# A change to a kernel

A Trainium2 kernel in raw Bass. Each change is traced through the code before it is run; then its result is given, and at the end why.

## The inputs

From the reference program:

~~~python
D_MODEL = 1024
BATCH = 1
SEQ = 512
DEPTH = 2
DEC_BATCH = 8
DEC_SEQ = 1
PAST_LEN = 2048
PAGE_SIZE = 128
N_MIXERS = 2
NSA_HEADS = 16
NSA_KV_HEADS = 4
HEAD_DIM = 64
NSA_GROUP = NSA_HEADS // NSA_KV_HEADS
NSA_Q = NSA_HEADS * HEAD_DIM
NSA_KV = NSA_KV_HEADS * HEAD_DIM
NSA_IN = NSA_Q + 6 * NSA_KV + 3 * NSA_HEADS
BLOCK = 64
TOP_BLOCKS = 16
N_LOCAL_BLOCKS = 2
WINDOW = 512
QUERY_BLOCK = 16
FORCE_SCORE = 1e4
HGRN_HEADS = 8
HGRN_DK = D_MODEL // HGRN_HEADS
HGRN_DV = D_MODEL // HGRN_HEADS
HGRN_CHUNK = 64
N_BUCKETS = 32
MAX_DISTANCE = 1024
D_FF = ((8 * D_MODEL + 3 * 256 - 1) // (3 * 256)) * 256
N_NSA = (DEPTH + 1) // 2
N_HGRN = DEPTH // 2
kernel_name = "nsa_hgrn2_hybrid_step"
_drawn_inputs = setup_inputs
def setup_inputs(seed: int = 0) -> dict:
    key = jax.random.key(seed)
    ks = jax.random.split(key, 24)
    n_pages = PAST_LEN // PAGE_SIZE
    n_used = DEC_BATCH * n_pages
    pool = n_used + (n_used + 3) // 4
    win_buf = min(WINDOW, PAST_LEN)
    nrm = jax.random.normal
    f32 = jnp.float32
    page_table = jax.random.permutation(ks[0], pool)[:n_used].reshape(DEC_BATCH, n_pages).astype(jnp.int32)
    return {
        "x_prompt": nrm(ks[1], (BATCH, SEQ, D_MODEL), f32),
        "x_sample": nrm(ks[2], (DEC_BATCH, DEC_SEQ, D_MODEL), f32),
        "cache_cmp_kv": nrm(ks[3], (N_NSA, pool, PAGE_SIZE, 2, NSA_KV_HEADS, HEAD_DIM), f32),
        "cache_slc_kv": nrm(ks[4], (N_NSA, pool, PAGE_SIZE, 2, NSA_KV_HEADS, HEAD_DIM), f32),
        "state_win_kv": nrm(ks[5], (N_NSA, DEC_BATCH, win_buf, 2, NSA_KV_HEADS, HEAD_DIM), f32),
        "state_hgrn": 0.5 * nrm(ks[6], (N_HGRN, DEC_BATCH, HGRN_HEADS, HGRN_DK, HGRN_DV), f32),
        "page_table": page_table,
        "norm_w": 1.0 + 0.05 * nrm(ks[7], (DEPTH, 4, D_MODEL), f32),
        "nsa_w_in": nrm(ks[8], (N_NSA, D_MODEL, NSA_IN), f32) * D_MODEL ** -0.5,
        "nsa_w_out": nrm(ks[9], (N_NSA, NSA_Q, D_MODEL), f32) * NSA_Q ** -0.5,
        "nsa_cmp_pe": 0.1 * nrm(ks[10], (N_NSA, 2, BLOCK, HEAD_DIM), f32),
        "nsa_cmp_w1": nrm(ks[11], (N_NSA, 2, BLOCK * HEAD_DIM, HEAD_DIM), f32) * (BLOCK * HEAD_DIM) ** -0.5,
        "nsa_cmp_w2": nrm(ks[12], (N_NSA, 2, HEAD_DIM, HEAD_DIM), f32) * HEAD_DIM ** -0.5,
        "rel_bias": 0.5 * nrm(ks[13], (N_BUCKETS, NSA_HEADS), f32),
        "hgrn_w_in": nrm(ks[14], (N_HGRN, D_MODEL, 4 * D_MODEL), f32) * D_MODEL ** -0.5,
        "hgrn_w_out": nrm(ks[15], (N_HGRN, D_MODEL, D_MODEL), f32) * D_MODEL ** -0.5,
        "hgrn_norm_w": 1.0 + 0.05 * nrm(ks[16], (N_HGRN, HGRN_DV), f32),
        "hgrn_lb_logits": nrm(ks[17], (DEPTH, HGRN_HEADS * HGRN_DK), f32),
        "ffn_w_gu": nrm(ks[18], (DEPTH, D_MODEL, 2 * D_FF), f32) * D_MODEL ** -0.5,
        "ffn_w_down": nrm(ks[19], (DEPTH, D_FF, D_MODEL), f32) * D_FF ** -0.5,
    }
def setup_inputs(seed=0):
    import zlib
    import numpy as np
    out = dict(_drawn_inputs(seed))
    spreads = {}
    factors = {}
    for name, (base, spread) in spreads.items():
        noise = np.random.default_rng([zlib.crc32(name.encode()), seed]).standard_normal(out[name].shape)
        drawn = base * np.exp(spread * noise) if base else spread * noise
        out[name] = __import__('jax').numpy.asarray(drawn.astype(out[name].dtype))
    for name, factor in factors.items():
        out[name] = (out[name] * factor).astype(out[name].dtype)
    return out
~~~

## The kernel

This version passes the check below. Parts that the changes do not touch are left out, as marked.

~~~python
from contextlib import ExitStack
import numpy as np
import concourse.bass as bass
from concourse import mybir
F32 = mybir.dt.float32
F32R = mybir.dt.float32r
I32 = mybir.dt.int32
ALU = mybir.AluOpType
ACT = mybir.ActivationFunctionType
AX = mybir.AxisListType.X
P = 128
D_MODEL = 1024
KC = D_MODEL // P
SEQ = 512
NB = 8
T = SEQ + NB
TH = T // 2
TILES = SEQ // P
PAST = 2048
PAGES = PAST // P
POOL = 160
HEADS, KVH, HD = 16, 4, 64
GP = KVH // 2
REP = HEADS // KVH
BLOCK = 64
NBLK = PAST // BLOCK
PBLK = SEQ // BLOCK
# ... lines 28 to 32 left out
HH = 8
NSA_UNITS = 21
# ... lines 35 to 38 left out
Q_U, CK_U, CV_U, SK_U, SV_U, WK_U, WV_U, GATE_U = 0, 8, 10, 12, 14, 16, 18, 20
RING = 4
# ... lines 41 to 43 left out
class Seq:
    def __init__(self, eng, sem, base=0):
        self.eng, self.sem, self.base, self.n = eng, sem, base, 0
# ... lines 47 to 50 left out
    def wait(self, n=None):
        self.eng.wait_ge(self.sem, self.base + (self.n if n is None else n))
    def link(self, ins):
        self(ins)
        self.wait()
class Core:
    def __init__(self, nc, ctx):
        self.nc = nc
        sb = lambda n, s, d=F32: ctx.enter_context(nc.sbuf_tensor(n, s, d))
        sem = lambda n: ctx.enter_context(nc.semaphore(n))
        self.X = sb("X", [P, KC, T])
        self.rstd = sb("rstd", [P, T])
        self.ring = sb("ring", [P, RING, SUBK * P])
        self.nw = sb("nw", [P, 2, 4, KC])
        self.ident = sb("ident", [P, P])
        self.ones = sb("ones", [P, P])
        self.loaded = [sem(f"weights_loaded{s}") for s in range(RING)]
# ... lines 68 to 80 left out
def load_pages(eng, c, dst, src, first, count, loaded):
    def one(x):
        page = eng.value_load(c.pages[0:1, bass.ds(x + first, 1)], min_val=0, max_val=POOL - 1)
        eng.dma_start(dst[:, bass.ds(x, 1), :].rearrange("p o n -> p (o n)"),
                      src[bass.ds(page, 1)].rearrange("o p n -> p (o n)")).then_inc(loaded, 16)
    if count < 8:
        for x in range(count):
            one(x)
    else:
        with eng.Fori(0, count // 4) as i:
            for x in range(4):
                one(i * 4 + x)
def linear(c, name, w, n_units, subs, kcs, src, evac, nxt, scale=None, beside=None, norm=None):
# ... lines 94 to 99 left out
    with ExitStack() as ctx:
# ... lines 101 to 108 left out
        post, ssq, y, sq = norm or (None, None, None, None)
        means = (norm is not None) + (post is not None)
        if norm is not None:
            summed, inverse, rooted, scaled, squared, added, own_done = [nc.alloc_semaphore(f"{name}_{n}") for n in
# ... lines 113 to 115 left out
        def rounds(eng, cut, first_done=None, tail=None):
# ... lines 117 to 164 left out
        def _(act):
# ... lines 166 to 169 left out
            def cut_source():
                if post is not None:
                    root(1)
                for k in range(kcs):
# ... lines 174 to 177 left out
                    if norm is not None:
                        if k >= 2:
                            act.wait_ge(added, k - 1)
                        act.activation(sq[:, k % 2, :], src[:, k, :], ACT.Square).then_inc(squared, 1)
# ... lines 182 to 186 left out
        def _(dve):
            def cut(i, s):
                dve.wait_ge(c.loaded[s], i * 16 + 16 * base_load[s])
# ... lines 190 to 244 left out
        def _(pe):
# ... lines 246 to 268 left out
            def add_squares(k):
                pe.wait_ge(squared, k + 1)
                token_sums(ps[2], sq[:, k % 2, :], k == 0, k == kcs - 1).then_inc(added, 1)
# ... lines 272 to 289 left out
def evac_scaled(c, dst, per=RING):
    def evac(eng, ps, j, i, ready):
        if eng is not c.nc.vector or j is None:
            return
        ready(eng, j, i)
        if isinstance(i, int):
            eng.tensor_tensor(pairs(dst[:, i * per + j, :]), ps[j][:, :, 0:TH], pairs(c.rstd[:, :]), ALU.mult)\
               .then_inc(c.psum_free[j], 1)
        else:
            eng.tensor_tensor(dst[:, bass.ds(i * per + j, 1), :].rearrange("p o (h t) -> p (o h) t", h=2),
                              ps[j][:, :, 0:TH], pairs(c.rstd[:, :]), ALU.mult).then_inc(c.psum_free[j], 1)
    return evac
def evac_swiglu(c, Hh, Hl, a_t, g_t, sems):
    a_act, made, used = sems
    base_free = list(c.freed)
    def evac(eng, ps, j, i, ready):
        if j is None:
            if eng is c.nc.gpsimd:
                for m in range(2):
                    eng.sem_inc(used[m], 1)
# ... lines 310 to 316 left out
        if eng is c.nc.scalar and not is_g:
            eng.wait_ge(c.psum_free[j], i + (base_free[j] + 1))
            eng.activation(a_t[:, m, :], a_t[:, m, :], ACT.Silu).then_inc(a_act[m], 1)
        if eng is c.nc.gpsimd and is_g:
# ... lines 321 to 324 left out
            at = i * 4 + 2 * m
            eng.tensor_tensor(hi, a_t[:, m, :], g_t[:, m, :], ALU.mult).then_inc(made, 1)
            eng.wait_ge(made, at + 1)
            eng.tensor_tensor(g_t[:, m, :], a_t[:, m, :], g_t[:, m, :], ALU.mult).then_inc(made, 1)
            eng.wait_ge(made, at + 2)
# ... lines 330 to 332 left out
def evac_squares(c, dst, sq, ssq, sems, per):
    squared, added = sems
    base_free = list(c.freed)
    def evac(eng, ps, j, i, ready):
# ... lines 337 to 340 left out
        if eng is c.nc.scalar:
# ... lines 342 to 344 left out
            eng.activation(out, ps[j][:, :, 0:TH], ACT.Copy).then_inc(c.psum_free[j], 1)
        if eng is c.nc.vector:
# ... lines 347 to 350 left out
            eng.tensor_tensor(sq[:, :], v, v, ALU.mult).then_inc(squared, 1)
            eng.wait_ge(squared, i * per + (j + 1))
            eng.tensor_tensor(ssq[:, :], ssq[:, :], sq[:, :], ALU.add).then_inc(added, 1)
    return evac
def norm_step(c, name, ssq, post, out=None):
    nc = c.nc
    with ExitStack() as ctx:
        sem = lambda n: nc.alloc_semaphore(f"{name}_{n}")
        summed, inverse, rooted, own_done, scaled, saved = [sem(n) for n in
# ... lines 360 to 365 left out
        def _(sp):
            if out is not None:
                for k in range(KC):
                    sp.wait_ge(x_new[k % 2], k // 2 + 1)
                    sp.dma_start(out[:, k, :], c.X[:, k, :]).then_inc(saved, 16)
                sp.wait_ge(saved, 16 * KC)
# ... lines 372 to 381 left out
        def _(pool):
            for k in range(1, KC, 2):
                pool.wait_ge(scaled, k + 1)
                pool.tensor_tensor(c.X[:, k, :], c.X[:, k, :], y[:, 1, :], ALU.add).then_inc(x_new[1], 1)
                pool.wait_ge(x_new[1], k // 2 + 1)
        @block.vector
        def _(dve):
            own = Seq(dve, own_done)
            dve.wait_ge(summed, 1)
            own.link(dve.tensor_scalar(pairs(c.rstd[:, :]), ps[:, :, 0:TH], 1.0 / D_MODEL, EPS, ALU.mult, ALU.add))
            dve.reciprocal(c.rstd[:, :], c.rstd[:, :]).then_inc(inverse, 1)
            dve.wait_ge(rooted, 1)
            for k in range(KC):
                if k >= 3 and k % 2:
                    dve.wait_ge(x_new[1], k // 2)
                dve.scalar_tensor_tensor(y[:, k % 2, :], post[0][:, k, :], post[1][:, k:k + 1], c.rstd[:, :],
                                         ALU.mult, ALU.mult).then_inc(scaled, 1)
                if k % 2 == 0:
                    dve.wait_ge(scaled, k + 1)
                    dve.tensor_tensor(c.X[:, k, :], c.X[:, k, :], y[:, 0, :], ALU.add).then_inc(x_new[0], 1)
                    dve.wait_ge(x_new[0], k // 2 + 1)
PAGES_A_CHUNK = 32
def compress(c, HT, d, rows, first_in, kcT, kcBD, vcS, v_rep):
# ... lines 405 to 543 stand in the diff
        sem = lambda n: nc.alloc_semaphore(f"set_{n}")
        sb = lambda n, s: ctx.enter_context(nc.sbuf_tensor(f"set_{n}", s, F32))
        oh = sb("onehot", [N_BUCKETS + 1, 2, 1024])
        R = sb("bias_row", [16, 1024])
        sg = sb("gates", [48, T])
        ps = [ctx.enter_context(nc.psum_tensor(f"set_ps{j}", [P, 512], F32)) for j in range(6)]
        loaded, scaled, gated, row_ready, row_out = [sem(n) for n in
            ("loaded", "q_scaled", "gates", "bias_row", "bias_row_out")]
        made, moved, gate_out = sem("psum_ready"), sem("psum_moved"), sem("gates_out")
        bias_part = sem("block_bias_parts")
        block = ctx.enter_context(nc.Block())
        @block.sync
        def _(sp):
            sp.dma_start(oh[:, :, :], d["onehot_rows"]).then_inc(loaded, 16)
            sp.dma_start(tabs[:, :], d["tabs"]).then_inc(loaded, 16)
            sp.wait_ge(gated, 1)
            sp.dma_start(d["gate_scratch"], sg[:, SEQ:T]).then_inc(gate_out, 16)
            sp.wait_ge(moved, 2)
            sp.dma_start(d["bias_scratch"], R[:, :]).then_inc(row_out, 16)
            sp.wait_ge(row_out, 16)
            sp.dma_start(d["bias_skew"], bass.AP(d["bias_scratch"].tensor, 0, [[0, P], [1024, HEADS], [1, SKEW]]))\
# ... lines 565 to 567 left out
        def _(pe):
            pe.wait_ge(loaded, 32)
# ... lines 570 to 572 left out
            for x in range(PBLK + 2 * (TILES - 1)):
                at = BLOCK * (2 * (TILES - 1) - x) - (BLOCK - 1) + 511
# ... lines 575 to 583 left out
            for i in range(TILES):
                b = ps[5] if i % 2 == 0 else ps[0]
                if i == 1:
                    pe.wait_ge(moved, 2)
                if i >= 2:
                    pe.wait_ge(moved, 4 + i)
# ... lines 590 to 596 left out
        def _(dve):
            dve.tensor_scalar(HT[:, 0:8, :], HT[:, 0:8, :], HD ** -0.5, None, ALU.mult).then_inc(scaled, 1)
            for j in range(2):
                dve.wait_ge(made, j + 1)
                dve.tensor_copy(R[:, j * 512:(j + 1) * 512], ps[j][0:16, :]).then_inc(moved, 1)
            dve.wait_ge(made, 3)
            for i in range(TILES):
                x = 2 * (TILES - 1) - 2 * i
                ins = dve.tensor_copy(biasC[:, i], ps[2][:, x * 16:(x + PBLK) * 16].rearrange("p (n h) -> p h n", n=PBLK))
                ins.then_inc(moved if i == TILES - 1 else bias_part, 1)
            dve.wait_ge(made, 4)
            dve.tensor_copy(gT[:, :, :], ps[3][:, 0:192].rearrange("p (i n) -> p i n", i=TILES)).then_inc(moved, 1)
            dve.wait_ge(made, 5)
            dve.tensor_copy(Vnew[:, :], ps[4][0:NB, :]).then_inc(moved, 1)
            for i in range(TILES):
                dve.wait_ge(made, 6 + i)
                dve.tensor_copy(Vtok[:, i, :], (ps[5] if i % 2 == 0 else ps[0])[:, :]).then_inc(moved, 1)
def prompt_compressed(c, HT, d, kcBD, v_rep, T_bias, biasC, gT, Otok, skew_out):
    nc = c.nc
    with ExitStack() as ctx:
        sem = lambda n: nc.alloc_semaphore(f"pc_{n}")
        sb = lambda n, s: ctx.enter_context(nc.sbuf_tensor(f"pc_{n}", s, F32))
        S = sb("scores", [P, TILES * HEADS, PBLK])
# ... lines 620 to 628 left out
        scores, shifted, expd, probs, turned, turned_out, outs, outs_moved, own_done = [sem(n) for n in
# ... lines 630 to 640 left out
        def _(pe):
            for i in range(TILES):
                for u in range(8):
                    at = (i * 8 + u) * 16
# ... lines 645 to 666 left out
        def _(dve):
            own = Seq(dve, own_done)
            dve.wait_ge(mask_in, 16)
            for g2 in range(2):
                dve.tensor_tensor(BDv[:, :, g2, :],
                                  v_rep[:, g2 * HD:(g2 + 1) * HD].unsqueeze(1).broadcast_to([P, 8, HD]),
                                  mask[:, :].rearrange("p (c g) -> p c g", g=2)[:, :, g2].unsqueeze(2)
                                  .broadcast_to([P, 8, HD]), ALU.mult).then_inc(bd_done, 1)
# ... lines 675 to 692 left out
def prompt_attention(c, HT, d, T_bias, Vtok, gT, Otok):
# ... lines 694 to 696 left out
    with ExitStack() as ctx:
        sem = lambda n: nc.alloc_semaphore(f"pa_{n}")
        sb = lambda n, s: ctx.enter_context(nc.sbuf_tensor(f"pa_{n}", s, F32))
# ... lines 700 to 711 left out
        staged, cleared = [sem(f"chunk{s}_staged") for s in range(2)], sem("cleared")
        scored, biased, expd, turned, turned_out, mixed, merged, own_done = [sem(n) for n in
# ... lines 714 to 719 left out
        def _(sp):
            sp.dma_start(d["kv_out"], HT[:, CK_U:GATE_U, :]).then_inc(kv_saved, 16)
            sp.wait_ge(kv_saved, 16)
        @block.gpsimd
        def _(pool):
            pool.wait_ge(cleared, 2)
            with pool.Fori(0, GP) as gp:
                with pool.Fori(0, 2) as rr:
                    for s in range(2):
                        pool.wait_ge(merged, (gp * 4 + rr * 2) + (s + 1))
                        u = gp * REP + rr * 2 + s
                        own = Seq(pool, staged[s], (gp * 2 + rr) * 4)
                        for g2 in range(2):
                            rows = slice(g2 * HD, (g2 + 1) * HD)
# ... lines 734 to 738 left out
        def _(pe):
            with pe.Fori(0, GP) as gp:
                with pe.Fori(0, 2) as rr:
                    it = gp * 2 + rr
                    for n in range(N + 3):
                        if n < N:
                            s, g2, br, i = items[n]
# ... lines 746 to 752 left out
                        if 2 <= n < N + 2:
                            m = n - 2
                            s, g2, br, i = items[m]
# ... lines 756 to 762 left out
                        if n >= 3:
                            m = n - 3
                            s, g2, br, i = items[m]
# ... lines 766 to 768 left out
                            at = (br * 2 + g2) * TILES + i
# ... lines 770 to 789 left out
        def _(dve):
# ... lines 791 to 794 left out
            with dve.Fori(0, GP) as gp:
                with dve.Fori(0, 2) as rr:
# ... lines 797 to 820 left out
                    for n in range(N + 2):
                        if n < N:
                            s, g2, br, i = items[n]
# ... lines 824 to 832 left out
                        if n >= 2:
                            m = n - 2
                            s, g2, br, i = items[m]
# ... lines 836 to 844 left out
def turn_outputs(c, Otok):
    nc = c.nc
    with ExitStack() as ctx:
        ps = [ctx.enter_context(nc.psum_tensor(f"to_ps{j}", [P, 512], F32)) for j in range(2)]
        turned = nc.alloc_semaphore("to_turned")
        moved = nc.alloc_semaphore("to_moved")
# ... lines 851 to 864 left out
def sample_scores(c, HT, d, tabs, kcT, psS, psW, psM, consts):
    nc = c.nc
    PG, SLOTS = 8, 4
    with ExitStack() as ctx:
        sem = lambda n: nc.alloc_semaphore(f"ss_{n}")
        sb = lambda n, s: ctx.enter_context(nc.sbuf_tensor(f"ss_{n}", s, F32))
# ... lines 871 to 874 left out
        loaded, wk_in, patched, out_done, cleared, q_in = [sem(n) for n in
# ... lines 876 to 911 left out
        def _(dve):
# ... lines 913 to 917 left out
            for g2 in range(2):
                rows = slice(g2 * HD, (g2 + 1) * HD)
                for g in range(GP):
                    at = g * 136 + g2
# ... lines 922 to 953 left out
def sample_softmax(c, d, Ps, psS, psW, psM, consts, Vnew, early):
# ... lines 955 to 958 left out
    with ExitStack() as ctx:
        sem = lambda n: nc.alloc_semaphore(f"sx_{n}")
        sb = lambda n, s: ctx.enter_context(nc.sbuf_tensor(f"sx_{n}", s, F32))
# ... lines 962 to 971 left out
        g_in, own_done, shifted, expd, cmp_ready, summed = [sem(n) for n in
# ... lines 973 to 1041 left out
def sample_values(c, d, Ps, vcS, early):
# ... lines 1043 to 1048 left out
    with ExitStack() as ctx:
        sem = lambda n: nc.alloc_semaphore(f"sv_{n}")
        sb = lambda n, s: ctx.enter_context(nc.sbuf_tensor(f"sv_{n}", s, F32))
# ... lines 1052 to 1058 left out
        out_done, turned, moved, mixed, picked = [sem(n) for n in ("win_out", "turned", "moved", "mixed", "picked")]
# ... lines 1060 to 1126 left out
        def _(dve):
# ... lines 1128 to 1138 left out
            for g2 in range(2):
                rows = slice(g2 * HD, (g2 + 1) * HD)
                for g in range(GP):
                    at = g * 8 + g2
                    dve.tensor_copy(c.XW[rows, g * REP:(g + 1) * REP, SEQ:T],
                                    ps_back[rows, :, g, at:at + 7:2].rearrange("p b r -> p r b")).then_inc(picked, 1)
def hgrn_gates(c, HT, d):
    nc = c.nc
    with ExitStack() as ctx:
        sem = lambda n: nc.alloc_semaphore(f"hg_{n}")
        sb = lambda n, s: ctx.enter_context(nc.sbuf_tensor(f"hg_{n}", s, F32))
# ... lines 1150 to 1153 left out
        loaded, shifted, expd, sig, own_done, f_done = [sem(n) for n in
# ... lines 1155 to 1184 left out
def hgrn_prompt(c, HT, d):
# ... lines 1186 to 1193 left out
    with ExitStack() as ctx:
        sem = lambda n: nc.alloc_semaphore(f"hp_{n}")
        sb = lambda n, s, t=F32: ctx.enter_context(nc.sbuf_tensor(f"hp_{n}", s, t))
        two = lambda n: [sb(f"{n}_{x}", [P, SEQ]) for x in range(2)]
# ... lines 1198 to 1202 left out
        A = sb("A", [P, SEQ])
        masks = sb("masks", [P, NF, P], I32)
        S = [sb(f"S{j}", [P, P]) for j in range(2)]
# ... lines 1206 to 1469 left out
def hgrn_sample(c, HT, d):
    nc = c.nc
    with ExitStack() as ctx:
        sem = lambda n: nc.alloc_semaphore(f"hs_{n}")
        sb = lambda n, s: ctx.enter_context(nc.sbuf_tensor(f"hs_{n}", s, F32))
        S0 = sb("state", [P, HH, NB, P])
        rows = sb("rows", [NB, 2, HH, P])
        vm = sb("v_masked", [NB, 2, NB, P])
        K = sb("keys", [P, HH, NB])
        ps_big = ctx.enter_context(nc.psum_tensor("hs_turned", [P, 2 * HH, P], F32))
        ps_k1 = ctx.enter_context(nc.psum_tensor("hs_outer", [P, NB, P], F32))
        ps_o = ctx.enter_context(nc.psum_tensor("hs_o", [P, HH, NB], F32))
        ps_t = ps_big[0:NB].rearrange("p (a h) n -> p a h n", a=2)
        ps_k = [ps_big[:, 0:NB, :], ps_k1[:, :, :]]
        turned, rows_in, masked, scaled, outer, stepped, mixed, picked, keys = [sem(n) for n in
            ("turned", "rows_in", "v_masked", "scaled", "outer", "stepped", "mixed", "picked", "keys")]
        loaded = [sem(f"head{h}_loaded") for h in range(HH)]
# ... lines 1487 to 1489 left out
        def _(sp):
            for h in range(HH):
                sp.dma_start(S0[:, h], d["state_hgrn"][:, h]).then_inc(loaded[h], 16)
# ... lines 1493 to 1497 left out
        def _(pe):
# ... lines 1499 to 1503 left out
            pe.wait_ge(rows_in, 1)
# ... lines 1505 to 1520 left out
        def _(pool):
            pool.wait_ge(rows_in, 1)
# ... lines 1523 to 1529 left out
        def _(dve):
            dve.tensor_scalar(K[:, :, :], HT[:, 8:16, SEQ:T], -1.0, 1.0, ALU.mult, ALU.add).then_inc(keys, 1)
            dve.wait_ge(turned, 1)
            dve.tensor_copy(rows[:, :, :, :], ps_t).then_inc(rows_in, 1)
            for h in range(HH + 1):
                if h < HH:
                    dve.wait_ge(loaded[h], 16)
                    dve.tensor_tensor(S0[:, h], S0[:, h], HT[:, 8 + h, SEQ:T].unsqueeze(2).broadcast_to([P, NB, P]),
                                      ALU.mult).then_inc(scaled, 1)
                if h:
                    dve.wait_ge(scaled, h)
                    dve.wait_ge(outer, h)
                    dve.tensor_tensor(S0[:, h - 1], S0[:, h - 1], ps_k[(h - 1) % 2], ALU.add).then_inc(stepped, 1)
            dve.wait_ge(mixed, 1)
            dve.tensor_copy(c.XW[:, :, SEQ:T], ps_o[:, :, :]).then_inc(picked, 1)
def hgrn_norm(c, HT, sq, onw):
    nc = c.nc
    with ExitStack() as ctx:
        sem = lambda n: nc.alloc_semaphore(f"hn_{n}")
        sb = lambda n, s: ctx.enter_context(nc.sbuf_tensor(f"hn_{n}", s, F32))
# ... lines 1550 to 1554 left out
        squared, summed, mean_in, rooted, own_done, spread_in, gated, normed, consts = [sem(n) for n in
# ... lines 1556 to 1574 left out
        def _(act):
            for h in range(HH):
                act.activation(sq[:, h, :], c.XW[:, h, :], ACT.Square).then_inc(squared, 1)
# ... lines 1578 to 1598 left out
def program(nc, d):
    with ExitStack() as top:
        c = Core(nc, top)
        c.pages = top.enter_context(nc.sbuf_tensor("pages", [1, NB * PAGES], I32))
        onw = top.enter_context(nc.sbuf_tensor("hgrn_norm_w", [P, 1], F32))
        loaded = top.enter_context(nc.semaphore("setup_loaded"))
        with nc.Block() as block:
            @block.sync
            def _(sp):
                for dst, src in ((c.X[:, :, :], "x"), (c.nw[:, :, :, :], "norm_w"), (c.ident[:, :], "ident"),
                                 (c.pages[:, :], "page_table"), (onw[:, :], "hgrn_norm_w")):
                    sp.dma_start(dst, d[src]).then_inc(loaded, 16)
                for s in range(RING):
                    load_tile(sp, c, d["nsa_w_in"], s, s, KC)
                sp.wait_ge(loaded, 80)
            @block.gpsimd
            def _(pool):
                pool.memset(c.ones[:, :], 1.0)
                for s in range(RING):
                    pool.sem_inc(c.psum_free[s], 1)
        c.loads = [1] * RING
        def swiglu(layer, nxt, post):
            with ExitStack() as ctx:
                Hh, Hl = [ctx.enter_context(nc.sbuf_tensor(f"ffn{layer}_h_{n}", [P, FF, T], F32R)) for n in ("hi", "lo")]
                with ExitStack() as inner:
                    sb = lambda n, s: inner.enter_context(nc.sbuf_tensor(f"ffn{layer}_{n}", s, F32))
                    a_t, g_t = sb("a", [P, 2, T]), sb("g", [P, 2, T])
                    sems = ([nc.alloc_semaphore(f"ffn{layer}_silu{m}") for m in range(2)],
                            nc.alloc_semaphore(f"ffn{layer}_made"),
                            [nc.alloc_semaphore(f"ffn{layer}_used{m}") for m in range(2)])
                    linear(c, f"gu{layer}", d[f"w_gu{layer}"], 2 * FF, 1, KC, c.X,
                           evac_swiglu(c, Hh, Hl, a_t, g_t, sems), (d[f"w_down{layer}"], SUBK), c.nw[:, layer, 2],
                           norm=(post, ssq, a_t, g_t))
                mixed(f"down{layer}", d[f"w_down{layer}"], 2, SUBK, (Hh, Hl), nxt, c.XW, ssq)
        def mixed(name, w, subs, kcs, src, nxt, Y, ssq):
            with nc.sbuf_tensor(f"{name}_sq", [P, T], F32) as sq:
                sems = [nc.alloc_semaphore(f"{name}_{n}") for n in ("squared", "added")]
                linear(c, name, w, KC, subs, kcs, src, evac_squares(c, Y, sq, ssq, sems, RING // subs), nxt)
        with ExitStack() as nsa:
            nsa.enter_context(nc.cleanup_on_exit())
            sb = lambda n, s: nsa.enter_context(nc.sbuf_tensor(n, s, F32))
            HT = sb("HT", [P, NSA_UNITS, T])
            kcT = sb("kcT", [P, NB * PAGES * 4])
            kcBD = sb("kcBD", [P, GP, 2, PBLK])
# ... lines 1643 to 1649 stand in the diff
                    for x in range(4):
                        page = sp.value_load(c.pages[0:1, bass.ds(step * 4 + x, 1)], min_val=0, max_val=POOL - 1)
# ... lines 1652 to 1661 stand in the diff
            c.XW = sb("attention_out", [P, KC, T])
            with ExitStack() as pr:
                sp_ = lambda n, s: pr.enter_context(nc.sbuf_tensor(n, s, F32))
                Otok = sp_("Otok", [P, TILES, D_MODEL])
                Vtok = sp_("Vtok", [P, TILES, 4 * P])
                gT = sp_("gT", [P, TILES, 48])
                T_bias = sp_("T_bias", [P, HEADS, SEQ])
                with ExitStack() as bc:
                    biasC = bc.enter_context(nc.sbuf_tensor("biasC", [P, TILES, HEADS, PBLK], F32))
                    skew_out = nc.alloc_semaphore("bias_skew_out")
                    attention_setup(c, HT, d, tabs, biasC, Vtok, gT, Vnew, skew_out)
                    prompt_compressed(c, HT, d, kcBD, v_rep, T_bias, biasC, gT, Otok, skew_out)
                prompt_attention(c, HT, d, T_bias, Vtok, gT, Otok)
                turn_outputs(c, Otok)
            with ExitStack() as sa:
                ss = lambda n, s: sa.enter_context(nc.sbuf_tensor(n, s, F32))
                Ps = (ss("Pslc", [P, PAST + 1]), ss("Pwin", [P, WIN]), ss("Pcmp", [P, 2, P]), None)
                bmask, gsum = ss("bmask", [P, NB]), ss("gsum", [P, P])
                with ExitStack() as pp:
                    psS = pp.enter_context(nc.psum_tensor("psS", [P, 4, 512], F32))
                    psW = pp.enter_context(nc.psum_tensor("psW", [P, 512], F32))
# ... lines 1683 to 1685 left out
                    early = (wv, vb, Vn, *[nc.alloc_semaphore(f"sv_{n}") for n in ("win_in", "v_new_in", "win_patched")],
                             *[[nc.alloc_semaphore(f"sv_pages{x}_{n}") for x in range(V_SLOTS)] for n in ("in", "in_by_pool")])
                    sample_softmax(c, d, Ps, psS, psW, psM, (bmask, gsum), Vnew, early)
                sample_values(c, d, Ps, vcS, early)
            with nc.sbuf_tensor("nsa_out_ssq", [P, T], F32) as squares:
# ... lines 1691 to 1693 left out
        ssq = top.enter_context(nc.sbuf_tensor("squares_summed", [P, T], F32))
        with nc.cleanup_on_exit():
            swiglu(0, (d["hgrn_w_in"], KC), None)
        with ExitStack() as hg:
# ... lines 1698 to 1700 left out
            with nc.sbuf_tensor("hgrn_in_y", [P, 2, T], F32) as y, nc.sbuf_tensor("hgrn_in_sq", [P, 2, T], F32) as sq:
# ... lines 1702 to 1706 left out
            with nc.sbuf_tensor("hgrn_squares", [P, HH, T], F32) as squares:
# ... lines 1708 to 1748 left out
def kernel(x_prompt, x_sample, cache_cmp_kv, cache_slc_kv, state_win_kv, state_hgrn, page_table, norm_w, nsa_w_in,
# ... lines 1750 to 1753 left out
    A = lambda a: np.asarray(a)
    C = np.ascontiguousarray
    a = shape_constants()
    x = np.concatenate([A(x_prompt)[0], A(x_sample)[:, 0]], 0)
    a["x"] = C(x.T.reshape(KC, P, T).transpose(1, 0, 2))
    a["norm_w"] = C(A(norm_w).reshape(2, 4, KC, P).transpose(3, 0, 1, 2))
    a["page_table"] = A(page_table).reshape(1, NB * PAGES)
    a["hgrn_norm_w"] = C(A(hgrn_norm_w)[0].reshape(P, 1))
    w = A(nsa_w_in)[0]
    nq, nkv = HEADS * HD, 6 * KVH * HD
    wq = w[:, :nq].reshape(D_MODEL, GP, 2, REP, HD).transpose(0, 1, 3, 2, 4).reshape(D_MODEL, nq)
    wg = w[:, nq + nkv:].reshape(D_MODEL, 3, GP, 2, REP).transpose(0, 1, 2, 4, 3).reshape(D_MODEL, 48)
    w = np.concatenate([wq, w[:, nq:nq + nkv], wg, np.zeros((D_MODEL, 80), np.float32)], 1)
    a["nsa_w_in"] = unit_tiles(w, 1, KC)
    wo = A(nsa_w_out)[0].reshape(GP, 2, REP, HD, D_MODEL).transpose(0, 2, 1, 3, 4).reshape(nq, D_MODEL)
    a["nsa_w_out"] = unit_tiles(wo, 1, KC)
    a["hgrn_w_in"] = unit_tiles(A(hgrn_w_in)[0], 1, KC)
    a["hgrn_w_out"] = unit_tiles(A(hgrn_w_out)[0], 1, KC)
    for l in range(2):
# ... lines 1773 to 1780 stand in the diff
    sw = np.roll(A(state_win_kv)[0], -1, axis=1)
# ... lines 1782 to 1797 stand in the diff
    a["lb_logits"] = C(A(hgrn_lb_logits).reshape(2, HH, P).transpose(2, 0, 1))
    a["state_hgrn"] = C(A(state_hgrn)[0].transpose(2, 1, 0, 3))
    nc = bacc.Bacc("TRN2", target_bir_lowering=False, num_devices=1)
    d = {n: nc.dram_tensor(f"in_{n}", v.shape, mybir.dt.from_np(v.dtype), kind="ExternalInput").ap()
         for n, v in a.items()}
    outs = {"y": (P, KC, T), "kv_out": (P, 12, T), "win_k_out": (P, NB, GP, WIN), "win_v_out": (P, NB, 4, 2 * P),
            "hgrn_p_out": (P, HH, P), "hgrn_s_out": (P, HH, NB, P)}
    for n, s in outs.items():
        d[n] = nc.dram_tensor(f"out_{n}", s, F32, kind="ExternalOutput").ap()
    d["gate_scratch"] = nc.dram_tensor("gate_scratch", (48, NB), F32, kind="Internal").ap()
    d["bias_skew"] = nc.dram_tensor("bias_skew", (P, HEADS, SKEW), F32, kind="Internal").ap()
    d["bias_scratch"] = nc.dram_tensor("bias_scratch", (16, 1024), F32, kind="Internal").ap()
    program(nc, d)
    r = run_bass_kernel_spmd(nc, [{f"in_{n}": v for n, v in a.items()}], core_ids=[0]).results[0]
    o = {n: np.asarray(r[f"out_{n}"]) for n in outs}
    y = o["y"].transpose(2, 1, 0).reshape(T, D_MODEL)
    kv = o["kv_out"].reshape(2, HD, 3, 2, GP, T).transpose(2, 5, 3, 4, 0, 1).reshape(3, T, 2, KVH, HD)
    wk = o["win_k_out"].reshape(2, HD, NB, GP, WIN).transpose(2, 4, 3, 0, 1).reshape(NB, WIN, KVH, HD)
    wv = o["win_v_out"].transpose(1, 2, 0, 3).reshape(NB, WIN, KVH, HD)
    return (C(y[None, :SEQ]), C(y[SEQ:, None]), C(kv[0][None, None, :SEQ]), C(kv[1][None, None, :SEQ]),
            C(kv[2][None, None, :SEQ]), C(o["hgrn_p_out"].transpose(1, 0, 2)[None, None]),
            C(kv[0][None, SEQ:, None]), C(kv[1][None, SEQ:, None]), C(np.stack([wk, wv], 2)[None]),
            C(o["hgrn_s_out"].transpose(2, 1, 0, 3)[None]))
~~~

## The check

Each version is built for the chip and then run in the instruction-level simulator with its race detector on. The run must end, and the outputs must be finite and agree with the reference within bounds. A version can fail by a data race, a semaphore race, a deadlock, NaN or inf, wrong values, a read of memory that it has not written, or a refusal by the build. The simulator fills memory that was never written with NaN and refuses most reads of bytes that still belong to an earlier tile.

## Change 1, to the kernel above

~~~diff
--- before.py
+++ after.py
@@ -405,139 +405,138 @@
     nc = c.nc
     CH = PAGES_A_CHUNK
     NCH = NB * PAGES // CH
+    TP = BLOCK // 2
+    PR = GP * PBLK
     with ExitStack() as ctx:
         sem = lambda n: nc.alloc_semaphore(f"cmp_{n}")
         sb = lambda n, s: ctx.enter_context(nc.sbuf_tensor(f"cmp_{n}", s, F32))
-        w1 = sb("w1", [P, 2, BLOCK // 2, P])
-        free = sb("small", [P, 1786])
-        HN = NB * PAGES * 4 + 2 * PBLK
-        hid = free[:, 0:2 * HN].rearrange("p (a n) -> p a n", a=2)
-        hid_rep = free[:, 2 * HN:2 * HN + P].rearrange("p (a b n) -> p a b n", a=GP, b=8)
-        pe_in = free[:, 1400:1528].rearrange("p (a n) -> p a n", a=2)
-        w2 = free[:, 1528:1784].rearrange("p (a n) -> p a n", a=2)
-        pe_w = free[:, 1784:1786]
+        w1 = sb("w1", [P, 2, TP, HD])
+        w2 = sb("w2", [P, 2, P])
+        pe_in = sb("pe", [P, 2, TP])
+        z = sb("prompt_pairs", [P, 2, TP, 2, PR + 1])
+        hid = sb("hidden", [P, 2, NB * PAGES * 4 + PR])
+        hid_rep = sb("hidden_rep", [P, GP, 8, PBLK])
+        pe_w = sb("pe_products", [P, 2])
         ps_c = [ctx.enter_context(nc.psum_tensor(f"cmp_ps{j}", [P, 512], F32)) for j in range(2)]
+        ps_p = ctx.enter_context(nc.psum_tensor("cmp_psp", [P, 512], F32))
         ps_k = ctx.enter_context(nc.psum_tensor("cmp_psk", [P, 512], F32))
         ps_q = ctx.enter_context(nc.psum_tensor("cmp_psq", [P, 512], F32))
         ps_v = ctx.enter_context(nc.psum_tensor("cmp_psv", [P, 512], F32))
-        small, w1_in = sem("small_loaded"), [sem(f"w1_half{h}_loaded") for h in range(2)]
-        rows_in = [sem(f"rows{s}_loaded") for s in range(2)]
-        rows_sw = [sem(f"rows{s}_loaded_by_pool") for s in range(2)]
-        w1_used = sem("w1_half0_used")
-        beside_in, pe_out = sem("prompt_rows_ready"), sem("pe_copied")
+        ps_r = ctx.enter_context(nc.psum_tensor("cmp_psr", [P, 512], F32))
+        small, w1_in = sem("small_loaded"), [sem(f"w1_{kv}_loaded") for kv in range(2)]
+        rows_in = [[sem(f"rows{s}_loaded_by_{q}") for s in range(2)] for q in ("sp", "act", "pool")]
+        pairs_ready = sem("prompt_pairs_ready")
         chunk_done = [sem(f"chunk{s}_products") for s in range(2)]
-        chunk_out = [sem(f"chunk{s}_silu") for s in range(2)]
-        prompt_out, second, moved, own_done = sem("prompt_silu"), sem("second_products"), sem("rep_ready"), sem("chain")
+        prompt_done, pe_out, prompt_out, hidden = sem("prompt_products"), sem("pe_copied"), sem("prompt_silu"), sem("silu")
+        second, moved, own_done = sem("second_products"), sem("rep_ready"), sem("chain")
         block = ctx.enter_context(nc.Block())
-        PR = GP * PBLK + 1
-        slot = lambda x: rows[:, (1 - x) * CH * 256:(2 - x) * CH * 256].rearrange("p (g n) -> p g n", g=CH)
-        beside = rows[:, 2 * CH * 256:]
-        def group(g):
-            return (g % NCH) ^ 1
-        def load_chunk(eng, g, at, count, loaded=None):
+        slot = lambda x: rows[:, x * CH * 256:(x + 1) * CH * 256].rearrange("p (g n) -> p g n", g=CH)
+        SHARE = ((0, 11), (11, 11), (22, 10))
+        def load_chunk(eng, g, who):
+            at, count = SHARE[who]
             eng.wait_ge(chunk_done[g % 2], g // 2)
-            load_pages(eng, c, slot(g % 2)[:, at:at + count], d["cache_cmp"][g // NCH], group(g) * CH + at, count,
-                       (loaded or rows_in)[g % 2])
+            for x in range(at, at + count):
+                page = eng.value_load(c.pages[0:1, g % NCH * CH + x:g % NCH * CH + x + 1], min_val=0, max_val=POOL - 1)
+                eng.dma_start(slot(g % 2)[:, x, :], d["cache_cmp"][g // NCH, bass.ds(page, 1)].rearrange("o p n -> p (o n)"))\
+                   .then_inc(rows_in[who][g % 2], 16)
         @block.sync
         def _(sp):
-            def load_w1(kv, h):
-                sp.dma_start(w1[:, h].rearrange("p t n -> p (t n)"), d["cmp_w1"][kv, h]).then_inc(w1_in[h], 16)
-            load_w1(0, 0)
-            sp.dma_start(pe_in[:, :, :], d["cmp_pe"]).then_inc(small, 16)
-            sp.dma_start(w2[:, :, :], d["cmp_w2"]).then_inc(small, 16)
-            load_w1(0, 1)
+            for kv in range(2):
+                sp.dma_start(w1[:, kv], d["cmp_w1"][:, kv]).then_inc(w1_in[kv], 16)
+                if kv == 0:
+                    sp.dma_start(pe_in[:, :, :], d["cmp_pe"]).then_inc(small, 16)
+                    sp.dma_start(w2[:, :, :], d["cmp_w2"]).then_inc(small, 16)
             for g in range(2, 2 * NCH):
-                if g == NCH + 1:
-                    sp.wait_ge(w1_used, 1)
-                    load_w1(1, 0)
-                    sp.wait_ge(chunk_done[1], NCH // 2)
-                    load_w1(1, 1)
-                load_chunk(sp, g, 0, 12)
+                load_chunk(sp, g, 0)
         @block.gpsimd
         def _(pool):
             for g in range(2, 2 * NCH):
-                load_chunk(pool, g, 24, 8, rows_sw)
+                load_chunk(pool, g, 2)
         @block.tensor
         def _(pe):
+            def chunk(g):
+                kv, s, q = g // NCH, g % 2, g % NCH
+                for t in range(TP):
+                    for g2 in range(2):
+                        mm = pe.matmul(ps_c[kv][g2 * HD:(g2 + 1) * HD, q * CH * 4:(q + 1) * CH * 4], w1[:, kv, t, :],
+                                       slot(s)[:, :, t * 8 + g2 * 4:t * 8 + g2 * 4 + 4], start=t == 0, stop=t == TP - 1)
+                mm.then_inc(chunk_done[s], 1)
+            def prompt(kv):
+                for t in range(TP):
+                    for g2 in range(2):
+                        mm = pe.matmul(ps_p[g2 * HD:(g2 + 1) * HD, kv * (PR + 1):(kv + 1) * (PR + 1)], w1[:, kv, t, :],
+                                       z[:, kv, t, g2, :], start=t == 0, stop=t == TP - 1)
+                mm.then_inc(prompt_done, 1)
+            pe.wait_ge(w1_in[0], 16)
+            pe.wait_ge(first_in, 16 * 2 * CH)
+            chunk(0)
+            chunk(1)
+            pe.wait_ge(pairs_ready, 1)
+            prompt(0)
+            pe.wait_ge(w1_in[1], 16)
+            prompt(1)
+            for g in range(2, 2 * NCH):
+                for who in range(3):
+                    pe.wait_ge(rows_in[who][g % 2], 16 * SHARE[who][1] * (g // 2))
+                chunk(g)
             pe.wait_ge(small, 32)
-            for kv in range(2):
-                pe.wait_ge(w1_in[0], 16 * (kv + 1))
-                for ch in range(NCH):
-                    s = ch % 2
-                    n = kv * (NCH // 2) + ch // 2
-                    cols = P + PR if ch == 0 else P
-                    if ch == 0:
-                        pe.wait_ge(beside_in, kv + 1)
-                    if n == 0:
-                        pe.wait_ge(first_in, 16 * 2 * CH)
-                    else:
-                        pe.wait_ge(rows_in[s], 16 * 24 * n)
-                        pe.wait_ge(rows_sw[s], 16 * 8 * n)
-                        pe.wait_ge(chunk_out[s], n)
-                    if kv and ch == 0:
-                        pe.wait_ge(prompt_out, 1)
-                    first = (1 - s) * CH * 256
-                    for t in range(BLOCK):
-                        if ch == 0 and t == BLOCK // 2:
-                            pe.wait_ge(w1_in[1], 16 * (kv + 1))
-                        mm = pe.matmul(ps_c[s][:, 0:cols], w1[:, t // 32, t % 32, :],
-                                       rows[:, first + t:first + (cols - 1) * BLOCK + t + 1:BLOCK],
-                                       start=t == 0, stop=t == BLOCK - 1)
-                        if ch == NCH - 1 and t == 31 and kv == 0:
-                            mm.then_inc(w1_used, 1)
-                    mm.then_inc(chunk_done[s], 1)
-            pe.wait_ge(chunk_out[0], NCH)
-            pe.wait_ge(chunk_out[1], NCH)
             pe.wait_ge(prompt_out, 2)
+            pe.matmul(ps_q[:, 0:16], w2[:, 0, :], hid[:, 0, 512:528], start=True, stop=True).then_inc(second, 1)
+            pe.wait_ge(moved, 1)
+            pe.matmul(ps_r[:, 0:P], hid_rep[:, :, :, :].rearrange("p a b n -> p (a b n)"), w2[:, 1, :],
+                      start=True, stop=True).then_inc(second, 1)
+            pe.wait_ge(hidden, 1)
             pe.matmul(ps_k[:, :], w2[:, 0, :], hid[:, 0, 0:512], start=True, stop=True).then_inc(second, 1)
-            pe.matmul(ps_q[:, 0:16], w2[:, 0, :], hid[:, 0, 512:528], start=True, stop=True).then_inc(second, 1)
+            pe.wait_ge(hidden, 2)
             for j in range(4):
                 mm = pe.matmul(ps_v[:, j * P:(j + 1) * P], hid[:, 1, j:512:4], w2[:, 1, :], start=True, stop=True)
             mm.then_inc(second, 1)
-            pe.wait_ge(moved, 1)
-            pe.matmul(ps_c[0][:, 0:P], hid_rep[:, :, :, :].rearrange("p a b n -> p (a b n)"), w2[:, 1, :],
-                      start=True, stop=True).then_inc(second, 1)
         @block.scalar
         def _(act):
+            for g in range(2, 4):
+                load_chunk(act, g, 1)
             for kv in range(2):
-                act.wait_ge(chunk_done[0], kv * (NCH // 2) + 1)
-                act.activation(pe_w[:, kv:kv + 1], ps_c[0][:, P + PR - 1:P + PR], ACT.Copy).then_inc(pe_out, 1)
+                act.wait_ge(prompt_done, kv + 1)
+                at = kv * (PR + 1)
+                act.activation(pe_w[:, kv:kv + 1], ps_p[:, at + PR:at + PR + 1], ACT.Copy).then_inc(pe_out, 1)
                 act.wait_ge(pe_out, kv + 1)
-                act.activation(hid[:, kv, 512:528], ps_c[0][:, P:P + PR - 1], ACT.Silu, bias=pe_w[:, kv:kv + 1])\
+                act.activation(hid[:, kv, 512:512 + PR], ps_p[:, at:at + PR], ACT.Silu, bias=pe_w[:, kv:kv + 1])\
                    .then_inc(prompt_out, 1)
-                for ch in range(NCH):
-                    s = ch % 2
-                    act.wait_ge(chunk_done[s], kv * (NCH // 2) + ch // 2 + 1)
-                    act.activation(hid[:, kv, group(ch) * P:(group(ch) + 1) * P], ps_c[s][:, 0:P], ACT.Silu,
-                                   bias=pe_w[:, kv:kv + 1]).then_inc(chunk_out[s], 1)
-                    if kv * NCH + ch + 2 < 2 * NCH:
-                        load_chunk(act, kv * NCH + ch + 2, 12, 12)
+            for kv in range(2):
+                for g in range(4 + 2 * kv, 6 + 2 * kv):
+                    load_chunk(act, g, 1)
+                act.wait_ge(chunk_done[0], (kv + 1) * NCH // 2)
+                act.wait_ge(chunk_done[1], (kv + 1) * NCH // 2)
+                act.activation(hid[:, kv, 0:512], ps_c[kv][:, :], ACT.Silu, bias=pe_w[:, kv:kv + 1]).then_inc(hidden, 1)
         @block.vector
         def _(dve):
             own = Seq(dve, own_done)
             dve.wait_ge(small, 32)
             for kv in range(2):
-                if kv:
-                    dve.wait_ge(chunk_done[0], 1)
-                at = GP * SEQ
-                own(dve.tensor_copy(beside[:, 0:at].rearrange("p (g t) -> p g t", g=GP),
-                                    HT[:, CK_U + 2 * kv:CK_U + 2 * kv + 2, 0:SEQ]))
-                own.link(dve.tensor_copy(beside[:, at:at + BLOCK], pe_in[:, kv, :]))
-                dve.sem_inc(beside_in, 1)
+                for g2 in range(2):
+                    for gp in range(GP):
+                        for par in range(2):
+                            own(dve.tensor_copy(
+                                z[par * HD:(par + 1) * HD, kv, :, g2, gp * PBLK:(gp + 1) * PBLK].rearrange("p t b -> p b t"),
+                                HT[g2 * HD:(g2 + 1) * HD, CK_U + 2 * kv + gp, 0:SEQ]
+                                .rearrange("p (b t two) -> p two b t", two=2, t=TP)[:, par]))
+                    own(dve.tensor_copy(z[:, kv, :, g2, PR], pe_in[:, kv, :]))
+            own.wait()
+            dve.sem_inc(pairs_ready, 1)
             own.link(dve.memset(kcBD[:, :, :, :], 0.0))
             dve.wait_ge(prompt_out, 2)
             dve.tensor_copy(hid_rep[:, :, :, :], hid[:, 1, 512:528].rearrange("p (g n) -> p g n", g=GP)
                             .unsqueeze(2).broadcast_to([P, GP, 8, PBLK])).then_inc(moved, 1)
             dve.wait_ge(second, 1)
-            own(dve.tensor_copy(kcT[:, :], ps_k[:, :]))
-            dve.wait_ge(second, 2)
             for g2 in range(2):
                 rows_g = slice(g2 * HD, (g2 + 1) * HD)
                 own(dve.tensor_copy(kcBD[rows_g, :, g2, :], ps_q[rows_g, 0:16].rearrange("p (g n) -> p g n", g=GP)))
+            dve.wait_ge(second, 2)
+            own(dve.tensor_copy(v_rep[:, :], ps_r[:, 0:P]))
             dve.wait_ge(second, 3)
-            own(dve.tensor_copy(vcS[:, :], ps_v[:, :]))
+            own(dve.tensor_copy(kcT[:, :], ps_k[:, :]))
             dve.wait_ge(second, 4)
-            own.link(dve.tensor_copy(v_rep[:, :], ps_c[0][:, 0:P]))
+            own.link(dve.tensor_copy(vcS[:, :], ps_v[:, :]))
 def attention_setup(c, HT, d, tabs, biasC, Vtok, gT, Vnew, skew_out):
     nc = c.nc
     with ExitStack() as ctx:
@@ -1643,7 +1642,7 @@
             vcS = sb("vcS", [P, 4 * P])
             v_rep = sb("v_rep", [P, P])
             with ExitStack() as cm:
-                rows = cm.enter_context(nc.sbuf_tensor("cmp_rows", [P, 2 * PAGES_A_CHUNK * 256 + (GP * PBLK + 1) * BLOCK], F32))
+                rows = cm.enter_context(nc.sbuf_tensor("cmp_rows", [P, 2 * PAGES_A_CHUNK * 256], F32))
                 first_in = nc.alloc_semaphore("cmp_first_rows_loaded")
                 def first_chunks(sp, step):
                     flat = rows[:, 0:2 * PAGES_A_CHUNK * 256].rearrange("p (g n) -> p g n", n=256)
@@ -1652,10 +1651,9 @@
                         sp.dma_start(flat[:, bass.ds(step * 4 + x, 1), :].rearrange("p o n -> p (o n)"),
                                      d["cache_cmp"][0, bass.ds(page, 1)].rearrange("o p n -> p (o n)"))\
                           .then_inc(first_in, 16)
-                linear(c, "nsa_in", d["nsa_w_in"], NSA_UNITS, 1, KC, c.X, evac_scaled(c, HT), (d["nsa_w_out"], KC),
-                       c.nw[:, 0, 0], beside=first_chunks,
-                       norm=(None, None, None, rows[:, 2 * PAGES_A_CHUNK * 256:2 * PAGES_A_CHUNK * 256 + 2 * T]
-                             .rearrange("p (a t) -> p a t", a=2)))
+                with nc.sbuf_tensor("nsa_in_sq", [P, 2, T], F32) as sq:
+                    linear(c, "nsa_in", d["nsa_w_in"], NSA_UNITS, 1, KC, c.X, evac_scaled(c, HT), (d["nsa_w_out"], KC),
+                           c.nw[:, 0, 0], beside=first_chunks, norm=(None, None, None, sq))
                 compress(c, HT, d, rows, first_in, kcT, kcBD, vcS, v_rep)
             Vnew = sb("Vnew", [NB, 4 * P])
             tabs = sb("tabs", [N_BUCKETS + 1, 16 + P])
@@ -1773,8 +1771,8 @@
         gu = A(ffn_w_gu)[l].reshape(D_MODEL, 2, FF, P).transpose(0, 2, 1, 3).reshape(D_MODEL, 2 * D_FF)
         a[f"w_gu{l}"] = unit_tiles(gu, 1, KC)
         a[f"w_down{l}"] = unit_tiles(A(ffn_w_down)[l], 2, SUBK)
-    cc = A(cache_cmp_kv)[0].reshape(POOL, P, 2, GP, 2, HD)
-    a["cache_cmp"] = C(cc.transpose(2, 0, 4, 5, 3, 1).reshape(2, POOL, P, GP * P))
+    cc = A(cache_cmp_kv)[0].reshape(POOL, 2, BLOCK // 2, 2, 2, GP, 2, HD)
+    a["cache_cmp"] = C(cc.transpose(4, 0, 3, 7, 2, 6, 5, 1).reshape(2, POOL, P, GP * P))
     cs = A(cache_slc_kv)[0].reshape(POOL, P, 2, GP, 2, HD)
     a["slc_k"] = C(cs[:, :, 0].transpose(0, 3, 4, 2, 1).reshape(POOL, P, GP * P))
     a["slc_v"] = C(cs[:, :, 1].reshape(POOL, P, 2 * P))
@@ -1782,16 +1780,14 @@
     sw = sw.reshape(NB, WIN, 2, GP, 2, HD)
     a["win_k"] = C(sw[:, :, 0].transpose(3, 4, 0, 2, 1).reshape(P, NB, GP, WIN))
     a["win_v"] = C(sw[:, :, 1].reshape(NB, 4, P, 2 * P).transpose(2, 0, 1, 3))
-    w1 = A(nsa_cmp_w1)[0].reshape(2, 2, 32, HD, HD)
-    bd = np.zeros((2, 2, 2, HD, 32, 2, HD), np.float32)
+    w1 = A(nsa_cmp_w1)[0].reshape(2, BLOCK // 2, 2, HD, HD)
+    a["cmp_w1"] = C(w1.transpose(2, 3, 0, 1, 4).reshape(P, 2, BLOCK // 2, HD))
     w2 = np.zeros((2, HD, 2, 2, HD), np.float32)
     for g in range(2):
-        bd[:, :, g, :, :, g, :] = w1.transpose(0, 1, 3, 2, 4)
         w2[g, :, :, g, :] = A(nsa_cmp_w2)[0].transpose(1, 0, 2)
-    a["cmp_w1"] = bd.reshape(2, 2, P, 32 * P)
     a["cmp_w2"] = w2.reshape(P, 2, P)
-    pe = A(nsa_cmp_pe)[0].transpose(2, 0, 1)
-    a["cmp_pe"] = C(np.concatenate([pe, pe], 0))
+    pe = A(nsa_cmp_pe)[0].reshape(2, BLOCK // 2, 2, HD)
+    a["cmp_pe"] = C(pe.transpose(2, 3, 0, 1).reshape(P, 2, BLOCK // 2))
     tab = np.concatenate([A(rel_bias).reshape(N_BUCKETS, GP, 2, REP).transpose(0, 1, 3, 2).reshape(N_BUCKETS, 16),
                           np.full((1, 16), NEG, np.float32)], 0)
     a["tabs"] = C(np.concatenate([tab] * (NB + 1), 1))
~~~

### Trace

**Step 1. The hunks in order.**
- Hunk 1, `compress`: `w1` becomes [P,2,32,64]. New SBUF buffers are `w2`, `pe_in`, `z`, `hid`, `hid_rep` and `pe_w`. PSUM gains `ps_p` and `ps_r`. Loads are split 11/11/10 over SP, ACT and Pool, with `rows_in[who][slot]`. The PE order, ACT evacuation, DVE pair building and the order of `second` all change.
- Hunk 2: `cmp_rows` shrinks to 2*32*256 floats.
- Hunk 3: the `linear` scratch becomes `nsa_in_sq` [P,2,T].
- Hunk 4: `cache_cmp` host layout.
- Hunk 5: `cmp_w1` and `cmp_pe` host layouts.

**Step 2. Is the contraction still the same sum?** The cache axes are pool, b, t, par, kv, gp, g2, hd. `transpose(4, 0, 3, 7, 2, 6, 5, 1)` gives kv, pool, (par hd), (t g2 gp b). Partition is par*64+hd and the free index is t*8+g2*4+gp*2+b, 256 in all. `slot(s)[:, :, t*8+g2*4 : +4]` takes 32 pages by 4, 128 columns, ordered page*4+gp*2+b, as the old stride-64 read gave. `w1` on the host is (par hd), kv, t, out, and token 2t+par matches both. `cmp_pe` has the same partition order. The values agree.

**Step 3. Prompt pairs.** PR = 2*8 = 16. For kv=0, g2=1, gp=0, par=1 the copy reads `HT[64:128, 8, 0:512]`, split as b=8, t=32, two=2, and takes element 1. It writes `z[64:128, 0, :, 1, 0:8]` viewed as p b t. Both sides are [64,8,32]. Last trip kv=1, gp=1 reads unit 11, a V unit. Column 16 gets `pe_in[:, kv, :]`, [P,32], for both g2. All 17 columns of every (kv,t,g2) are written on 128 partitions. There are 2*2*(4+1)=20 counted copies. `own.wait()` precedes `dve.sem_inc(pairs_ready, 1)`, so no NaN reaches `prompt`.

**Step 4. Page order.** `first_chunks` puts page index step*4+x in `flat` at that same index. The new slot x starts at x*CH*256, so slot 0 holds pages 0..31 and slot 1 holds 32..63. Chunk g=0 writes columns 0:128 and g=1 writes 128:256. Later loads use `g % NCH * CH + x`; g=7 loads pages 96..127 of kv 1. The old xor is gone on both sides, consistently.

**Step 5. Load counts.** At g=2 the wait is `chunk_done[0]` ≥ 1. PE then waits 16*11*1=176, 176 and 160 on the three semaphores. At g=5 it waits 352, 352 and 320 on slot 1. At g=7 it waits 528, 528 and 480. Can a later chunk's increments fill an earlier wait? Loads of g+2 wait for `chunk_done` of g, which comes after PE's wait for g. They cannot. The shares 0..10, 11..21 and 22..31 cover 32 pages.

**Step 6. Progress.** ACT loads g=2 and g=3, waits for `prompt_done` 1 and 2, then loads 4 and 5. PE runs `prompt(0)` and `prompt(1)` before chunk 2, and they need only `pairs_ready` and the weights. Loads 4 and 5 wait for `chunk_done` ≥ 2, which need loads 2 and 3 only. The kv=0 Silu waits for 2 and 2, so chunks 0..3. Loads 6 and 7 wait for 3, and the last Silu for 4 and 4. `moved` needs `prompt_out` 2 and no later product. No cycle appears.

**Step 7. Written bits.** `ps_c[kv][0:64]` and `[64:128]` interleave two groups in one bank. The outputs lie in quadrants 0,1 and 2,3. The Trainium skill's PSUM page states that groups in different quadrants of one bank are independent. A later chunk's `start` clears bits, not data, of finished columns. In `ps_p`, `prompt(1)` clears bits after `prompt(0)` finished. The sums stand.

**Step 8. Does anything read a bank while PE writes it?**
- `ps_c[0]`: ACT reads it after chunk 3, while PE writes `ps_c[1]`. Separate banks.
- `ps_c[1]`: read after chunk 7, with no later write.
- `ps_q`, `ps_r`, `ps_k`, `ps_v`: one product group each, each read after its `second` count.
- `ps_p`: kv 0 occupies columns 0:17 and kv 1 columns 17:34, so [P,512] is one bank for both.

PE's sequence there is `prompt(0)`, its last matmul incrementing `prompt_done`, then `pe.wait_ge(w1_in[1], 16)`, then `prompt(1)`. ACT's sequence is `act.wait_ge(prompt_done, 1)`, the Copy from `ps_p[:, 16:17]`, then the Silu from `ps_p[:, 0:16]`. Does any PE wait between the prompts name `pe_out` or `prompt_out`? The only one is `w1_in[1]`, a DMA count. PE's `prompt_out` wait stands after all chunks. The old guard `pe.wait_ge(prompt_out, 1)` before the second half went out with the removed block. ACT reads 128 partitions while PE's 64 matmuls write the same four quadrants of the same bank.

**Step 9. Can timing keep them apart?** `w1` kv 1 is 1 MiB and was issued at the block's start, while `chunk(0)` and `chunk(1)` run 64 matmuls of 128 columns each. It has probably landed, so `prompt(1)` follows `prompt(0)` at once. ACT has 22 DMAs to issue before its wait, 11 of them after chunk 1, while `prompt(0)` runs 64 matmuls. ACT's first read then falls on or near `prompt(1)`. Columns are disjoint, but the cited page makes bank × quadrant the unit of collision, so that does not help. No semaphore orders the pair on any schedule.

**Step 10. Remaining places.** PSUM here is 2+1+1+1+1+1=7 banks. The printed `hgrn_sample` already holds 4+2+1=7, so 7 fit. SBUF: `rows` loses 4,352 bytes and `w1` halves to 16 KiB. `z` adds 2*32*2*17*4=8,704 bytes and `nsa_in_sq` 4,160, which lives only during `linear`. During `linear` the sum falls by 192 bytes, and in `compress` it falls too, so what fitted before still fits. Matmul operands are SBUF fp32 with 64 output partitions starting at 0 or 64. `hid_rep` is written before `moved`. `kcT`, `vcS`, `v_rep` and `kcBD` are all written and linked.

**Step 11. Weighing.** Layouts, counts, first writes and progress close. One fault remains: `prompt(1)` writes bank `ps_p` with nothing ordering it against ACT's two kv 0 reads. Values stay right by bytes, so only a bank-level conflict check would see it. The forecast is a PSUM bank conflict reported at that pair, with some doubt whether the detector counts disjoint columns.

Verdict before the run: it fails with a data race (chance of passing: 32 in 100).

### Result

The version failed with a data race.

~~~text
PsumBankConflict: PSUM bank conflict (core 0): Activation READ(cmp_psp) and the earlier PE WRITE(cmp_psp) both use PSUM bank 2, partitions 0-31, and nothing orders them: the earlier instruction is PE instruction #1279 and engine Activation is only synchronized with PE instructions through #1216.
Prior Instruction I-3480 :  PE Matmult out=[dt.float32@cmp_psp_set+17:[[512, 64], [1, 17]]] in=[dt.float32@cmp_prompt_pairs_set+2142:[[2176, 128], [1, 17]], dt.float32@cmp_w1_set+4032:[[4096, 128], [1, 64]]] start_tensor_calc=False stop_tensor_calc=True tile_size=(128, 64) tile_position=(0, 0) 
Current Instruction I-4209 : ACT Activation wait:S[cmp_prompt_products]>=1 out=[dt.float32@cmp_pe_products_set:[[2, 128], [1, 1]]] in=[dt.float32@cmp_psp_set+16:[[512, 128], [1, 1]], 0, 1, 0] func=ActivationFunctionType.Copy  update:S[cmp_pe_copied]++1
~~~

## Trying a fix

Steps 8 and 9 found this fault. The PE write at `cmp_psp_set+17` is `prompt(1)` with t=31, g2=0; the ACT read at +16 is the kv 0 Copy. Its wait `cmp_prompt_products` ≥ 1 covers only `prompt(0)`, PE #1216. PE must wait for the kv 0 Silu too, the bank's second reader.

~~~diff
--- before.py
+++ after.py
@@ -475,4 +475,5 @@
             prompt(0)
             pe.wait_ge(w1_in[1], 16)
+            pe.wait_ge(prompt_out, 1)
             prompt(1)
             for g in range(2, 2 * NCH):
~~~

The first `prompt_out` count comes from the kv 0 Silu, which follows the Copy through `pe_out`, so both reads end before `prompt(1)`. ACT reaches them needing only chunks 0 and 1, the loads it issues and `prompt(0)`, all ahead of the new wait, so no cycle arises. The second count needs `prompt_done` 2, hence comes after the wait. The other banks have one group each or a read after their last write. What remains is a fault that the early stop hid. Chance of passing: 88 in 100.

The patched version passed the check.

The pass confirms that one `prompt_out` wait removes the reported conflict and opens no deadlock in the simulator; the patched version was not run on a chip. It cures the fault: the kv 0 Copy and Silu now both end before `prompt(1)` starts. It gives up any overlap of `prompt(1)` with these reads and keeps the rest of the change, with `compress` still at 7 banks. The printed lines show no other place to mend.

## Why change 1 failed

The deciding rule, from the Trainium skill's PSUM page, is that two engines must be ordered per bank × quadrant, even on disjoint columns. Before the change, `pe.wait_ge(chunk_out[s], n)` ahead of each later chunk in `ps_c[0]` held PE until a Silu that follows ACT's prompt reads; `pe.wait_ge(prompt_out, 1)` also named the kv 0 read. By that page a chip is harmed too when the accesses overlap in time: `PSUM_COLLISION` and mostly wrong read data.

The trace in hindsight. Step 8's account of `ps_p` and step 9 decided it, and both hold. Recounting 176/352/528, 20 copies, 4,352, 8,704 and 4,160 bytes and 7 banks agrees with the code.

Two statements about the matmuls are false, and neither hides a fault. Step 10 gives the matmuls 64 output partitions, which holds only for those with `w1`; the second products with `w2` write 128. Step 8 says of `ps_v` and its neighbours "one product group each". `ps_v` takes four matmuls, each with `start=True, stop=True`, on disjoint columns; the single `second` increment follows the last, so nothing breaks.

Step 11 doubted whether the detector counts disjoint columns, and the message settles that it does. Step 11's "Values stay right by bytes" speaks of byte overlap; on a chip a colliding read may still return wrong data. The pass of the patched version supports the closures on layouts, load counts and progress in the simulator, and no second fault showed.

To carry over. When two accumulations use different columns of one PSUM bank in the same quadrants, look for an ordering that makes either TensorE's next write there follow the other engine's last read of the earlier result, or that engine's read follow the last write of both; disjoint columns do not replace it.
